# A change to a kernel

A Trainium2 kernel in Tile. Each change is traced through the code before it is run; then its result is given, and at the end why.

## The inputs

From the reference program:

~~~python
D_MODEL = 2048
BATCH = 1
SEQ = 256
DEPTH = 2
CHUNK = 64
N_META = 16
D_FF = 4 * D_MODEL
MIX_WIDTH = D_MODEL
POOL_WIDTH = MIX_WIDTH // 2
POOL_WINDOWS = (2, 4, 8, 16)
POOL_GROUP = POOL_WIDTH // len(POOL_WINDOWS)
SSM_WIDTH = MIX_WIDTH - POOL_WIDTH
SSM_GROUP_CH = 16
SSM_GROUPS = SSM_WIDTH // SSM_GROUP_CH
SSM_STATE = 64
DT_MIN = 0.001
DT_MAX = 0.1
HEAD_DIM = 128
N_HEADS = D_MODEL // HEAD_DIM
N_KV_HEADS = 4
KV_GROUP = N_HEADS // N_KV_HEADS
IDX_HEADS = 16
IDX_DIM = 64
ROPE_THETA = 500000.0
ROPE_FRAC = 4
TOPK_MAX = 256
Q_BLOCK = 128
EPS = 1e-6
N_EVEN = (DEPTH + 1) // 2
N_ODD = DEPTH // 2
Q_W = N_HEADS * HEAD_DIM
KV_W = N_KV_HEADS * HEAD_DIM
IQ_W = IDX_HEADS * IDX_DIM
C_IN_WIDTH = Q_W + 2 * KV_W + IQ_W + IDX_DIM + IDX_HEADS
kernel_name = 'hybrid_pool_s5_dsa_block'
_drawn_inputs = setup_inputs
def setup_inputs(seed: int = 0) -> dict:
    key = jax.random.key(seed)
    ks = jax.random.split(key, 24)
    f32 = jnp.float32
    def nrm(k, shape, s):
        return jax.random.normal(k, shape, f32) * s
    n_idx = jnp.arange(SSM_STATE, dtype=f32)
    return {
        'x': nrm(ks[0], (BATCH, SEQ, D_MODEL), 1.0),
        'meta': nrm(ks[1], (N_META, D_MODEL), 1.0),
        'norm_g': 1.0 + nrm(ks[2], (DEPTH, 4, D_MODEL), 0.02),
        'ab_w_in': nrm(ks[3], (N_EVEN, D_MODEL, MIX_WIDTH), D_MODEL ** -0.5),
        'pool_w': nrm(ks[4], (N_EVEN, len(POOL_WINDOWS), POOL_GROUP, POOL_GROUP), POOL_GROUP ** -0.5),
        'pool_scale': 1.0 + nrm(ks[5], (N_EVEN, POOL_WIDTH), 0.02),
        's5_lambda_re': -0.5 + nrm(ks[6], (N_EVEN, SSM_GROUPS, SSM_STATE), 0.01),
        's5_lambda_im': math.pi * n_idx + nrm(ks[7], (N_EVEN, SSM_GROUPS, SSM_STATE), 0.01),
        's5_log_dt': jax.random.uniform(ks[8], (N_EVEN, SSM_GROUPS), f32, math.log(DT_MIN), math.log(DT_MAX)),
        's5_b_re': nrm(ks[9], (N_EVEN, SSM_GROUPS, SSM_STATE, SSM_GROUP_CH), (2.0 * SSM_GROUP_CH) ** -0.5),
        's5_b_im': nrm(ks[10], (N_EVEN, SSM_GROUPS, SSM_STATE, SSM_GROUP_CH), (2.0 * SSM_GROUP_CH) ** -0.5),
        's5_c_re': nrm(ks[11], (N_EVEN, SSM_GROUPS, SSM_GROUP_CH, SSM_STATE), (2.0 * SSM_STATE) ** -0.5),
        's5_c_im': nrm(ks[12], (N_EVEN, SSM_GROUPS, SSM_GROUP_CH, SSM_STATE), (2.0 * SSM_STATE) ** -0.5),
        's5_d': nrm(ks[13], (N_EVEN, SSM_GROUPS, SSM_GROUP_CH), 1.0),
        's5_w_glu': nrm(ks[14], (N_EVEN, SSM_WIDTH, SSM_WIDTH), SSM_WIDTH ** -0.5),
        'ab_w_out': nrm(ks[15], (N_EVEN, MIX_WIDTH, D_MODEL), MIX_WIDTH ** -0.5),
        'c_w_in': nrm(ks[16], (N_ODD, D_MODEL, C_IN_WIDTH), D_MODEL ** -0.5),
        'c_w_out': nrm(ks[17], (N_ODD, Q_W, D_MODEL), Q_W ** -0.5),
        'mlp_w1': nrm(ks[18], (DEPTH, D_MODEL, D_FF), D_MODEL ** -0.5),
        'mlp_w2': nrm(ks[19], (DEPTH, D_FF, D_MODEL), D_FF ** -0.5),
    }
def setup_inputs(seed=0):
    import zlib
    import numpy as np
    out = dict(_drawn_inputs(seed))
    spreads = {}
    factors = {}
    for name, (base, spread) in spreads.items():
        noise = np.random.default_rng([zlib.crc32(name.encode()), seed]).standard_normal(out[name].shape)
        drawn = base * np.exp(spread * noise) if base else spread * noise
        out[name] = __import__('jax').numpy.asarray(drawn.astype(out[name].dtype))
    for name, factor in factors.items():
        out[name] = (out[name] * factor).astype(out[name].dtype)
    return out
~~~

## The kernel

This version passes the check below. Parts that the changes do not touch are left out, as marked.

~~~python
import math
from contextlib import ExitStack, nullcontext
import numpy as np
import concourse.bass as bass
import concourse.tile as tile
from concourse import mybir
F32 = mybir.dt.float32
F32R = mybir.dt.float32r
I32 = mybir.dt.int32
AF = mybir.ActivationFunctionType
ALU = mybir.AluOpType
AX = mybir.AxisListType.X
MULT, ADD, SUB, MAX = ALU.mult, ALU.add, ALU.subtract, ALU.max
T = 272
D = 2048
META = 16
CHUNK = 64
EPS = 1e-6
NCH = 16
WINDOWS = (2, 4, 8, 16)
L = 8
NK = T // L
NUNIT = 8
TOPK = 64
NH = 16
HD = 128
NEG = -3.0e38
MASKED = 1.0e30
MAGIC = 12582912.0
N_HALF = 684
def f32split(x, bits):
    m, e = math.frexp(x)
    return math.ldexp(math.floor(m * 2 ** bits) / 2 ** bits, e)
class Stream:
    def __init__(self, nc, tc, wall, raw, wp):
        self.nc, self.tc, self.wall, self.raw, self.wp, self.hold = nc, tc, wall, raw, wp, None
        self.plan = []
        self.last = None
        self.marks = []
    def slots(self, pool, bufs, first=True):
        x, y = [(pool, bufs)] * bufs, [(self.wp, 4)] * 4
        self.pools, self.start = x + y if first else y + x, len(self.plan)
    def mark(self, label):
        self.marks.append((label, self.last.ins.name))
    def next(self, what, size=1024, whole=False):
        nc, i = self.nc, len(self.plan)
        self.plan.append(what)
        src = self.raw.tile([128, 1024], F32, name="wraw")
        n = 256 if i == 0 else 1024
        for o in range(0, 1024, n):
            nc.sync.dma_start(out=src[:, o:o + n], in_=self.wall[i][:, o:o + n])
        if whole:
            return src
        if self.hold and i >= self.hold[0]:
            with self.tc.issue_after(self.hold[1]), self.tc.issue_after(self.hold[2]):
                return self.parts(i, src, size)
        return self.parts(i, src, size)
    def parts(self, i, src, size):
        nc = self.nc
        hl, bufs = self.pools[(i - self.start) % len(self.pools)]
        hi = hl.tile([128, 1024], F32R, name="whi", bufs=bufs)
        lo = hl.tile([128, 1024], F32R, name="wlo", bufs=bufs)
        n = 256 if i == 0 else size
        for o in range(0, size, n):
            x = slice(o, o + n)
            nc.scalar.activation(out=hi[:, x], in_=src[:, x], func=AF.Copy)
            nc.vector.tensor_tensor(out=lo[:, x], in0=src[:, x], in1=hi[:, x].bitcast(F32), op=SUB)
        return hi, lo
def build(ctx, nc, tc, A, out, dbg=None, stop=None):
    vec, act, pe, sp, pool = nc.vector, nc.scalar, nc.tensor, nc.sync, nc.gpsimd
    sq = nc.gpsimd
    dbg = dbg or (lambda name, ap: None)
    keep = ctx.enter_context(tc.tile_pool(name="keep", bufs=1))
    resid = ctx.enter_context(tc.tile_pool(name="resid", bufs=2))
    apool = ctx.enter_context(tc.tile_pool(name="apool", bufs=4))
    wr = ctx.enter_context(tc.tile_pool(name="wr", bufs=4))
    small = ctx.enter_context(tc.tile_pool(name="small", bufs=3))
    tmp = ctx.enter_context(tc.tile_pool(name="tmp", bufs=4))
    mm = ctx.enter_context(tc.tile_pool(name="mm", bufs=2, space=bass.MemoryType.PSUM))
    sd = ctx.enter_context(tc.tile_pool(name="sd", bufs=4, space=bass.MemoryType.PSUM))
    dram = ctx.enter_context(tc.tile_pool(name="dram", bufs=1, space=bass.MemoryType.DRAM))
    wp = ctx.enter_context(tc.tile_pool(name="wp", bufs=4))
    st = Stream(nc, tc, A["wall"], wr, wp)
    ones = keep.tile([128, 128], F32, name="ones")
    vec.memset(ones, 1.0)
    eps = keep.tile([128, 1], F32, name="eps")
    vec.memset(eps, EPS)
    act.activation(out=eps, in_=eps, func=AF.Copy)
    g_t = keep.tile([128, 2, 4, NCH], F32, name="g_t")
    act.dma_start(out=g_t, in_=A["gT"])
    h = [resid.tile([128, 8, T], F32, name="h") for _ in range(2)]
    def load_h(c, n=4, queue=sp):
        queue.dma_start(out=h[c // 8][:, c % 8:c % 8 + n, :], in_=A["hT"][:, c:c + n, :])
# ... lines 94 to 96 left out
    ident = keep.tile([128, 128], F32, name="ident")
    spare = keep.tile([128, 1], F32, name="spare")
    vec.memset(spare, 1.0)
    def hx(c, t0=0):
        return h[c // 8][:, c % 8, t0:]
    def hx2(c, k, t0=0):
        return h[c // 8][:, c % 8:c % 8 + k, t0:]
    def pt2():
        return mm.tile([128, 2, 512], F32, name="mm")
    def ps1():
        return sd.tile([128, 512], F32, name="sd")
    def busy(o, k, after=None):
        with tc.high_priority(600):
            for _ in range(k):
                with tc.issue_after(after) if after else nullcontext():
                    after = pe.matmul(out=o[:, 384:512], lhsT=ones, rhs=ones, start=True, stop=True, skip_group_check=True).ins
    class Pair:
        def __init__(self, wide):
            self.t = [pt2()] if wide else [ps1(), ps1()]
        def m(self, i):
            return self.t[0][:, i, :] if len(self.t) == 1 else self.t[i]
        def spans(self, n, o=0):
            if len(self.t) == 1:
                return [(0, 2, self.t[0][:, :, o:o + n])]
            return [(i, 1, x[:, None, o:o + n]) for i, x in enumerate(self.t)]
    def tt(out, in0, in1, op):
        return vec.tensor_tensor(out=out, in0=in0, in1=in1, op=op)
    def soon():
        return tc.high_priority(600)
    def stt(out, in0, scalar, in1, op0, op1):
        return vec.scalar_tensor_tensor(out=out, in0=in0, scalar=scalar, in1=in1, op0=op0, op1=op1)
    def tsc(out, in0, s1, s2, op0, op1=None):
        if op1 is None:
            vec.tensor_scalar(out=out, in0=in0, scalar1=s1, scalar2=None, op0=op0)
        else:
            vec.tensor_scalar(out=out, in0=in0, scalar1=s1, scalar2=s2, op0=op0, op1=op1)
    def copy(out, in_, scale=1.0):
        return act.activation(out=out, in_=in_, func=AF.Copy, scale=scale)
    def split(hi, lo, src):
        copy(hi, src)
        tt(lo, src, hi.bitcast(F32), SUB)
    def three(o, wh, wl, ah, al, first, last):
        pe.matmul(out=o, lhsT=wh, rhs=ah, start=first, stop=False)
        pe.matmul(out=o, lhsT=wh, rhs=al, start=False, stop=False)
        st.last = pe.matmul(out=o, lhsT=wl, rhs=ah, start=False, stop=last)
    def two(o, wh, wl, both, ah, first, last):
        pe.matmul(out=o, lhsT=wh, rhs=both, start=first, stop=False, skip_group_check=True)
        st.last = pe.matmul(out=o[:, :256], lhsT=wl, rhs=ah, start=False, stop=last, skip_group_check=True)
    def linear(name, groups, kcs, actf, n, row0=0, col0=0, before=None, mid=None, m_outer=False,
               wide=None):
        pts = [Pair(i < 2 and not m_outer) for i in range(len(groups))]
        nq = len(kcs) // 4
        def product(pt, w, q, i, m):
            s = slice(i * 256 + m * 128, i * 256 + m * 128 + 128)
            c, ends = kcs[4 * q + i], (q == 0 and i == 0, q == nq - 1 and i == 3)
            if wide:
                two(pt.m(m), w[0][:, s], w[1][:, s], wide(c), actf(c)[0], *ends)
            else:
                three(pt.m(m)[:, :n], w[0][:, s], w[1][:, s], *actf(c), *ends)
        for q in range(nq):
            if before:
                before(q)
            for pt, g in zip(pts, groups):
                w = st.next((name, row0 + q * 512, 4, col0 + g * 256, 256))
                if mid and pt is pts[0]:
                    mid(q)
                for i, m in [(i, m) for m in range(2) for i in range(4)] if m_outer and q == nq - 1 else \
                        [(i, m) for i in range(4) for m in range(2)]:
                    product(pt, w, q, i, m)
        return pts
    class Sums:
        def __init__(self, n, late=2):
            self.n, self.late, self.squares = n, late, []
            self.acc = small.tile([128, T], F32, name="sqacc", bufs=2)
        def add(self, c, src):
            n = self.n
            if c == 0:
                act.activation(out=self.acc[:, :n], in_=src, func=AF.Square)
                return
            sq = tmp.tile([128, T], F32, name="sq", tag="t1", bufs=4)
            act.activation(out=sq[:, :n], in_=src, func=AF.Square)
            if c < NCH - self.late:
                tt(self.acc[:, :n], self.acc[:, :n], sq[:, :n], ADD)
            else:
                self.squares.append(sq)
        def totals(self, w, t0=0, runs=4, ps=None):
            ps = ps or ps1()
            parts = [self.acc] + self.squares
            for j, x in enumerate(parts):
                for i in range(runs):
                    self.end = pe.matmul(out=ps[:w, i:i + 1], lhsT=x[:, t0 + i * w:t0 + i * w + w], rhs=ones[:, 0:1],
                                         start=j == 0 and i == 0, stop=j == len(parts) - 1, skip_group_check=True)
            return ps
    def rstd_from(ps, w, n=4):
        v, s, r, t = (small.tile([128, 4], F32, name=x)[:w, :n] for x in ("nv", "ns", "nr", "nt"))
        act.activation(out=s, in_=ps[:w, :n], func=AF.Sqrt, bias=eps[:w], scale=1.0 / D)
        tsc(v, ps[:w, :n], 1.0 / D, EPS, MULT, ADD)
        vec.reciprocal(out=v, in_=v)
        tt(r, s, v, MULT)
        stt(t, s, -0.5, r, MULT, MULT)
        stt(r, t, 1.5, r, ADD, MULT)
        return r
    def root_table(last):
        with tc.issue_after(last.ins):
            act.activation(out=spare, in_=spare, func=AF.Sqrt)
    def bcast(r, w, ps=None):
        ps = ps or ps1()
        dg = tmp.tile([128, T], F32, name="dg", tag="t1", bufs=4)[:w, :4 * w]
        tt(dg.rearrange("p (i q) -> p i q", i=4), ident[:w, None, :w].to_broadcast([w, 4, w]),
           r[:, :, None].to_broadcast([w, 4, w]), MULT)
        bcast.last = pe.matmul(out=ps[:, :4 * w], lhsT=ones[:w, :], rhs=dg, start=True, stop=True, skip_group_check=True)
        return ps[:, :4 * w]
    def keep_bcast(r, w, ps=None):
        o = small.tile([128, T], F32, name="rb", bufs=2)
        copy(o[:, :4 * w], bcast(r, w, ps))
        return o
    def act_tiles():
        hi = [apool.tile([128, 8, T], F32R, name="a") for _ in range(2)]
        lo = [apool.tile([128, 8, T], F32R, name="a") for _ in range(2)]
        return hi, lo
    def side_by_side():
        x = [apool.tile([128, 8, T], F32R, name="a").rearrange("p (c s) t -> p c s t", s=2) for _ in range(4)]
        return [[y[:, :, s, :] for y in x] for s in range(2)] + [x]
    def chunk(hl, s, c, t0=0, n=None):
        k = 16 // len(hl[s])
        return hl[s][c // k][:, c % k, t0:t0 + (n or T - t0)]
    def acts(hl, t0=0, n=None):
        return lambda c: (chunk(hl, 0, c, t0, n), chunk(hl, 1, c, t0, n))
    def normed_split(layer, i, c, hl, t0=0):
        hi, lo = chunk(hl, 0, c, t0), chunk(hl, 1, c, t0)
        g = g_t[:, layer, i, c:c + 1]
        x = copy(hi, hx(c, t0), scale=g)
        stt(lo, hx(c, t0), g, hi.bitcast(F32), MULT, SUB)
        return x
    def residual(layer, i, mix, sums, t0, after):
        n = T - t0
        bt = ps1()
        ps = sums.totals(n // 4)
# ... lines 235 to 239 left out
        kept = small.tile([128, T], F32, name="rb", bufs=2)[:, :n]
        d = []
        def quarter(q):
            for c in (0, 1, 2) if q == 0 else (4 * q, 4 * q + 2):
# ... lines 244 to 247 left out
                t = tmp.tile([128, 2, T], F32, name="rt", tag="t2", bufs=4)[:, :k, :n]
# ... lines 249 to 256 left out
    def mlp(layer, a, t0, hpool, quarter):
        n = T - t0
        aget = acts(a, t0, n)
        wide = (lambda c: a[2][c // 4][:, c % 4, :, t0:]) if len(a) == 3 else None
        r = []
        sums = Sums(n, 0)
        facc = [resid.tile([128, 8, T], F32, name="acc") for _ in range(2)]
        def fx(c, k):
            return facc[c // 8][:, c % 8:c % 8 + k, :n]
        osums = Sums(n)
        w1, w2 = f"w1_{layer}", f"w2_{layer}"
        def squares(q):
            quarter(q)
            for c in range(max(0, 4 * q - 4), 4 * q):
                sums.add(c, hx(c, t0))
        def last_squares(q):
            if q == 3:
                for c in range(12, 16):
                    sums.add(c, hx(c, t0))
        def taken(g, pt, force=False):
            o = {}
            for (m, k, x), (_, _, y) in zip(pt.spans(n), pt.spans(n, 256 if wide else 0)):
                if force or wide:
                    o[g, m] = tmp.tile([128, 2, T], F32, name="rl", tag="t2", bufs=4)[:, :k, :n]
                    copy(o[g, m], y if wide else x)
                    if wide:
                        tt(o[g, m], o[g, m], x, ADD)
            return o
        def out1(g, pt, raws, fh, fl):
            raws = raws or taken(g, pt)
            for m, k, x in pt.spans(n):
                c = 2 * g + m
                rb = r[0][:, None, :n].to_broadcast([128, k, n])
                rl = raws[g, m] if raws else tmp.tile([128, 2, T], F32, name="rl", tag="t2", bufs=4)[:, :k, :n]
                stt(rl, rl if raws else x, 0.0, rb, MAX, MULT)
                act.activation(out=rl, in_=rl, func=AF.Square)
                split(fh[c // 8][:, c % 8:c % 8 + k, :n], fl[c // 8][:, c % 8:c % 8 + k, :n], rl)
        for b in range(4):
            fh = [hpool.tile([128, 8, T], F32R, name="f") for _ in range(2)]
            fl = [hpool.tile([128, 8, T], F32R, name="f") for _ in range(2)]
# ... lines 297 to 305 left out
                def spread(q):
                    if q == 2:
                        with tc.high_priority(250), tc.issue_after(st.last.ins):
                            r.append(keep_bcast(root, n // 4, ps))
                        for g, pt in zip(gs, pts):
                            out1(g, pt, raws, fh, fl)
# ... lines 312 to 337 left out
        return fx, osums
    def by_tokens(get, pts, name, row, col, qs, t_outer=False):
        ws = [st.next((name, row + 256 * q, 2, col, 512)) for q in qs]
        order = [(j, i, t) for j in range(len(qs)) for i in range(2) for t in range(2)]
        for j, i, t in sorted(order, key=lambda x: x[2]) if t_outer else order:
            (hi, lo), c = ws[j], 2 * qs[j] + i
            ah, al = get(c)
            s, w = slice(128 * t, 128 * t + 128), slice(512 * i, 512 * i + 512)
            three(pts[t], ah[:, s], al[:, s], hi[:, w], lo[:, w], c == 0, c == NCH - 1)
    def tail(b, fget, facc):
        f = [x.rearrange("p c t -> p (c t)")[:, :D] for x in facc]
        if b == 3:
            ht = [apool.tile([128, 8, T], F32, name="a").rearrange("p c t -> p (c t)")[:, :D] for _ in range(2)]
            gb = apool.tile([128, 8, T], F32, name="a").rearrange("p c t -> p (c t)")[:, :D]
# ... lines 352 to 358 left out
        ss = small.tile([128, 2, 4], F32, name="ss", bufs=1)
        for g in range(4):
# ... lines 361 to 368 left out
            for t in range(2):
# ... lines 370 to 374 left out
                if b == 3:
                    sq = tmp.tile([128, 2 * T], F32, name="sq", tag="t2", bufs=4)[:, :512]
                    act.activation(out=sq, in_=x, func=AF.Square, accum_out=ss[:, t, g:g + 1])
                    fg = tmp.tile([128, 2 * T], F32, name="fg", tag="t2", bufs=4)[:, :512] if end else x
# ... lines 379 to 387 left out
    def mixer0(mx):
        a = act_tiles()
        aget = acts(a)
        kd = dram.tile([NUNIT, 128, 15 * 16], F32, name="kd")
        qd = dram.tile([NUNIT, 128, 1024], F32, name="qd")
        lam = mx.tile([128, 3, 32], F32, name="lam")
        Uf = mx.tile([128, 64 * NK + 32], F32, name="U")
        Sf = mx.tile([128, 64 * NK + 32], F32, name="S")
        U, S = (x[:, :64 * NK].rearrange("p (x k) -> p x k", k=NK) for x in (Uf, Sf))
        for x in (Uf, Sf):
            pool.memset(x[:, 64 * NK:], 0.0)
        un = resid.tile([128, 8, T], F32, name="acc")
        w = T // 4
        tags = {"q": 2, "w": 1, "p": 2, "m1": 2, "qq": 2, "ut": 2}
        same = {"qq": "m1", "qr": "q", "yt": "ut", "pwa": "q", "pwb": "w"}
        def st_tile(name):
            tag = same.get(name, name)
            return mx.tile([128, 4 * T if tag == "p" else 1024], F32, name=name, tag=tag, bufs=tags[tag])[:, :1024]
        sums0 = Sums(T, 0)
        def squares(q):
            for c in range(4 * q, 4 * q + 4):
                sums0.add(c, hx(c))
        def prepare(q):
            if q == 0:
                act.dma_start(out=lam, in_=A["lam"])
                sq.dma_start(out=ident, in_=A["ident"])
            for c in range(4 * q, 4 * q + 4):
                normed_split(0, 0, c, a)
            if q:
                squares(q - 1)
        def ahead(q):
            if q < 3:
                load_h(4 * q + 4)
        def u_out(gs, pts):
            for g, pt in zip(gs, pts):
                for m, k, x in pt.spans(T):
                    tt(un[:, 2 * g + m:2 * g + m + k, :], x, rb[:, None, :].to_broadcast([128, k, T]), MULT)
# ... lines 425 to 444 left out
        pw = ssm_powers(mx, lam, st_tile)
        tz = []
        def toeplitz():
            p = len(tz)
            t = resid.tile([128, 8 * T], F32, name="tz", tag="h")[:, :2048].rearrange("p (u g x) -> p u g x", u=2, g=8)
            src = kd[2 * p:2 * p + 2].rearrange("u (g c) x -> c (u g) x", c=16)
            for j in range(L):
                sq.dma_start(out=t[16 * j:16 * j + 16].rearrange("p u g x -> p (u g) x"),
                             in_=src[:, :, 112 - 16 * j:240 - 16 * j])
            tz.append(t)
        work = ssm_tables(mx, pw, st_tile, u_in, U, S, kd, qd, toeplitz)
        count = [0]
        def fill(q):
            if count[0] % 3 == 0:
                next(work)
            count[0] += 1
        for g in (3,):
            u_out([g], linear("ab_in", [g], range(16), aget, T, col0=1024, before=fill))
        st.mark("in_ssm")
        up = resid.tile([128, 8, T], F32, name="acc")
        rc = mx.tile([128, 4, 16], F32, name="rc")
        sq.dma_start(out=rc, in_=A["rcount"])
        psc = mx.tile([128, 8], F32, name="psc")
        sq.dma_start(out=psc, in_=A["pscale"])
        def difference(g, win):
            u = up[:, 2 * g:2 * g + 2, :]
            cur, sh = u, 1
            while sh < win:
                nxt = tmp.tile([128, 2, T], F32, name="win", tag="t2", bufs=4)
                copy(nxt[:, :, :sh], cur[:, :, :sh])
                tt(nxt[:, :, sh:], cur[:, :, sh:], cur[:, :, :T - sh], ADD)
                cur, sh = nxt, sh * 2
            tt(cur[:, :, :16], cur[:, :, :16], rc[:, g:g + 1, :].to_broadcast([128, 2, 16]), MULT)
            stt(u[:, :, 16:], cur[:, :, 16:], 1.0 / win, u[:, :, 16:], MULT, SUB)
            tt(u[:, :, :16], cur[:, :, :16], u[:, :, :16], SUB)
        for g, win in enumerate(WINDOWS):
            pt, = linear("ab_in", [g], range(16), aget, T, before=fill)
            tt(up[:, 2 * g:2 * g + 2, :], pt.t[0][:, :, :T], rb[:, None, :].to_broadcast([128, 2, T]), MULT)
            difference(g, win)
        st.mark("in_pool")
        yp = [apool.tile([128, 8, T], F32R, name="a") for _ in range(2)]
        for g in range(4):
            if g % 2 == 0:
                wp = st.next(("pool", g * 256, 4, 0, 256), whole=True)
            pt = pt2()
            for k in range(2):
                for m in range(2):
                    o = (g % 2) * 512 + k * 256 + m * 128
                    st.last = pe.matmul(out=pt[:, m, :T], lhsT=wp[:, o:o + 128], rhs=up[:, 2 * g + k, :],
                                        start=k == 0, stop=k == 1)
            for m in range(2):
                c = 2 * g + m
                copy(yp[0][:, c, :], pt[:, m, :T], scale=psc[:, c:c + 1])
                stt(yp[1][:, c, :], pt[:, m, :T], psc[:, c:c + 1], yp[0][:, c, :].bitcast(F32), MULT, SUB)
        dbg("yp_hi", yp[0].bitcast(F32))
        st.mark("pool_w")
        g2 = [mx.tile([128, 4 * T], F32, name=f"g2{i}", tag="p", bufs=2).rearrange("p (c t) -> p c t", c=4) for i in range(2)]
        gl = [apool.tile([128, 8, T], F32R, name="a") for _ in range(2)]
        mix = [resid.tile([128, 8, T], F32, name="acc") for _ in range(2)]
        yget = lambda c: (yp[0][:, c, :], yp[1][:, c, :])
        def rest():
            for _ in work:
                yield
            yield from y_out(mx, pw, st_tile, Uf, Sf, S, toeplitz, tz, qd, gl, g2, turned)
        turned = []
        outs = rest()
        for g in range(8):
            pt, = linear("ab_out", [g], range(8), yget, T, before=lambda q: next(outs, None))
            copy(mix[g // 4][:, (2 * g) % 8:(2 * g) % 8 + 2, :], pt.t[0][:, :, :T])
        for _ in outs:
            pass
        st.mark("out1")
        ys = [apool.tile([128, 8, T], F32R, name="a") for _ in range(2)]
        gget = lambda c: (gl[0][:, c, :], gl[1][:, c, :])
        for gs in ([0, 1, 2], [3]):
            with tc.issue_after(turned[0]):
                pts = linear("glu", gs, range(8), gget, T)
            for g, pt in zip(gs, pts):
                for m, k, x in pt.spans(T):
                    c = slice(2 * g + m, 2 * g + m + k)
                    w2 = tmp.tile([128, 2, T], F32, name="rl", tag="t2", bufs=4)[:, :k]
# ... lines 526 to 533 left out
        h[:] = [resid.tile([128, 8, T], F32, name="h") for _ in range(2)]
        for q in range(4):
            load_h(4 * q)
        sums = Sums(T)
# ... lines 538 to 547 left out
    def ssm_powers(mx, lam, st_tile):
        space = [st_tile("pwa"), st_tile("pwb")]
        n = [0]
        def t(dt=F32, w=32):
            if (n[0] % 1024) + w > 1024:
                n[0] += 1024 - n[0] % 1024
            x = space[n[0] // 1024][:, n[0] % 1024:n[0] % 1024 + w]
            n[0] += w
            return x.bitcast(dt) if dt != F32 else x
# ... lines 557 to 608 left out
        def floor_half(o, x):
            tsc(o, x, 0.5, -0.25, MULT, ADD)
            tsc(o, o, MAGIC, None, ADD)
            tsc(o, o, MAGIC, None, SUB)
# ... lines 613 to 639 left out
        vec.reciprocal(out=den, in_=den)
# ... lines 641 to 648 left out
        f1 = mx.tile([128, 32, 2], F32, name="f1")
        f2 = mx.tile([128, 32, 2], F32, name="f2")
# ... lines 651 to 673 left out
        ard = mx.tile([128, 32, 2, 9], F32, name="ard")
        aix = mx.tile([128, 32, 2, 9], F32, name="aix")
        for i in range(2):
            vec.tensor_copy(ard[:, :, i, :], pr)
        vec.tensor_copy(aix[:, :, 0, :], pi)
        tsc(aix[:, :, 1, :], pi, -1.0, None, MULT)
        return f1, f2, ard, aix
    def ssm_tables(mx, pw, st_tile, u_in, U, S, kd, qd, toeplitz):
        f1, f2, ard, aix = pw
        kp = [mx.tile([128, 15 * 16], F32, name=f"kp{i}") for i in range(2)]
        xb = [mx.tile([128, 8, 2, 16], F32, name=f"xb{i}") for i in range(2)]
        for i in range(2):
            pool.memset(kp[i][:, :112], 0.0)
            pool.memset(xb[i], 0.0)
        sh = [128, 8, 8, 16]
        dk = mx.tile([128, NUNIT, 16], F32, name="dk")
        sq.dma_start(out=dk, in_=A["dk"])
        vec.memset(S[:, :, 0], 0.0)
        def first(i):
            bc = mx.tile([128, 528], F32, name="bc", tag="bc", bufs=2)[:, :512].rearrange("p (x a c) -> p x a c", x=4, a=8)
# ... lines 694 to 697 left out
            x1 = mx.tile([128, 8, 16], F32, name="x1", bufs=2)
            x2 = mx.tile([128, 8, 16], F32, name="x2", bufs=2)
# ... lines 700 to 726 left out
            return x1, x2, ad, ax
        def second(i, x1, x2, ad, ax):
            p, w = st_tile("p"), st_tile("w")
            p4, w4 = (x.rearrange("p (a j c) -> p a j c", a=8, j=8) for x in (p, w))
# ... lines 731 to 734 left out
                m1 = st_tile("m1")
# ... lines 736 to 750 left out
        for i in range(NUNIT):
# ... lines 752 to 755 left out
            if i in (3, 5):
                toeplitz()
            yield
    def y_out(mx, pw, st_tile, Uf, Sf, S, toeplitz, tz, qd, gl, g2, turned):
        a8, x8 = pw[2][:, :, :, 8], pw[3][:, :, :, 8]
        qs = {}
        def load(i):
            qs[i] = st_tile("qr" if i % 2 else "qq")
            sq.dma_start(out=qs[i], in_=qd[i])
        def sums_of(p):
            yt = st_tile("yt")
            pc = [ps1(), ps1()]
            def at(u, g):
                return pc[g % 2][64 * u:64 * u + 64, 128 * (g // 2):128 * (g // 2) + 128]
            for g in range(8):
                for u in range(2):
                    x = NK * (16 * p + 8 * u + g)
                    pe.matmul(out=at(u, g), lhsT=Uf[:, x:x + 64], rhs=tz[p][:, u, g, :],
                              start=g < 2, stop=False, skip_group_check=True)
            for a in range(4):
                for r in range(2):
                    for g in range(2):
                        for u in range(2):
                            half = slice(64 * g, 64 * g + 64)
                            x = NK * (16 * p + 8 * u + 2 * a + r)
                            last = pe.matmul(out=at(u, 2 * a + g), lhsT=Sf[half, x:x + 64],
                                             rhs=qs[2 * p + u][half, 256 * a + 128 * r:256 * a + 128 * r + 128],
                                             start=False, stop=r == 1, skip_group_check=True)
            v = yt.rearrange("p (j g c) -> p g j c", g=8, j=L)
            for x in range(2):
                copy(v[:, x::2], pc[x].rearrange("p (a j c) -> p a j c", a=4, j=L))
            return yt, last.ins
        def turned_back(p, yt):
            n = 64 + NK
            y = tmp.tile([128, 2, T], F32, name="y", tag="t2", bufs=4)
            for x in range(2):
                pd = ps1()
                for j in range(4):
                    o = 128 * (4 * x + j)
                    last = pe.transpose(pd[:, n * j:n * j + n], yt[:n, o:o + 128], ident[:n, :n])
                for u in range(2):
                    (copy if u else vec.tensor_copy)(
                        y[:, u].rearrange("p (k j) -> p j k", j=L)[:, 4 * x:4 * x + 4, :],
                        pd[:, :4 * n].rearrange("p (j k) -> p j k", k=n)[:, :, 64 * u:64 * u + NK])
            w = tmp.tile([128, 2, T], F32, name="w", tag="t2", bufs=4)
            act.activation(out=w, in_=y, func=AF.Square)
            tsc(w, w, 0.044715, 1.0, MULT, ADD)
            tt(w, w, y, MULT)
            act.activation(out=w, in_=w, func=AF.Tanh, scale=math.sqrt(2.0 / math.pi))
            i = 2 * p
            z = g2[i // 4][:, i % 4:i % 4 + 2, :]
            stt(z, w, 1.0, y, ADD, MULT)
            copy(gl[0][:, i:i + 2, :], z, scale=0.5)
            stt(gl[1][:, i:i + 2, :], z, 0.5, gl[0][:, i:i + 2, :].bitcast(F32), MULT, SUB)
            return last.ins
        for k in range(2, NK):
            hp = S[:, :, k - 1].rearrange("p (a r) -> p a r", r=2)
            hk = S[:, :, k].rearrange("p (a r) -> p a r", r=2)
            w1 = mx.tile([128, 32, 2], F32, name="w1", bufs=2)
            w2 = mx.tile([128, 32, 2], F32, name="w2", bufs=2)
            tt(w1, a8, hp, MULT)
            tt(w2, x8, hp[:, :, ::-1], MULT)
            tt(hk, hk, w1, ADD)
            tt(hk, hk, w2, ADD)
            if k == 16:
                for i in range(4):
                    load(i)
                for _ in range(2):
                    toeplitz()
            if k % 4 == 0:
                yield
        yield
        end, yts = None, []
        for step in range(NUNIT // 2 + 1):
            with soon():
                if step < NUNIT // 2:
                    if step + 2 < NUNIT // 2:
                        load(2 * step + 4)
                        load(2 * step + 5)
                    with tc.issue_after(end) if end else nullcontext():
                        yt, end = sums_of(step)
                    yts.append(yt)
                    yield
                if step:
                    with tc.issue_after(end):
                        end = turned_back(step - 1, yts[step - 1])
                    yield
        turned.append(end)
    def mixer1(a, at, quarter):
        aget = acts(a)
        scale = HD ** -0.5
        nkeys = (META + 128, T)
        first = (0, META + 128)
        gs = [0, 1, 2]
        sums = Sums(T, 0)
        def squares(q):
            quarter(q)
            for c in range(max(0, 4 * q - 4), 4 * q):
                sums.add(c, hx(c))
        def last_squares(q):
            if q == 3:
                for c in range(12, 16):
                    sums.add(c, hx(c))
        pts = linear("c_in", gs, range(16), aget, T, col0=2048, before=squares, mid=last_squares)
        rbank, xbank = ps1(), ps1()
        with tc.high_priority(250):
            root = rstd_from(sums.totals(T // 4, ps=rbank), T // 4)
        xk = xbank[:, :T]
        def index_keys(x):
            hi, lo = st.next(("c_in", 1024 * x, 8, 4096, 80), 640)
            for i in range(8):
                ah, al = aget(8 * x + i)
                three(xk[:80, :], hi[:, 80 * i:80 * i + 80], lo[:, 80 * i:80 * i + 80], ah, al,
                      x == 0 and i == 0, x == 1 and i == 7)
        index_keys(0)
        with tc.high_priority(250), tc.issue_after(st.last.ins):
            rb = keep_bcast(root, T // 4, rbank)
        slot = resid.tile([128, 8 * T], F32, name="acc")
        K = slot[:, :4 * T].rearrange("p (h t) -> p h t", h=4)
        bias = slot[:, 4 * T:6 * T].rearrange("p (q t) -> p q t", q=2)
        KI = slot[:, 6 * T:7 * T]
        V = at.tile([128, 3, 512], F32, name="V")
        rk = at.tile([32, 4, T], F32, name="rk", tag="xs", bufs=2)
        sp.dma_start(out=rk, in_=A["rope_k"])
        rp = at.tile([128, 2, 2, 24], F32, name="rp")
        sp.dma_start(out=rp, in_=A["rope_q"])
        def kv_out(g, pt):
            for m, k, x in pt.spans(T):
                rbb = rb[:, None, :].to_broadcast([128, k, T])
                if g < 2:
                    tt(K[:, 2 * g + m:2 * g + m + k, :], x, rbb, MULT)
                    continue
                vt = tmp.tile([128, 2, T], F32, name="vt", tag="t2", bufs=4)[:, :k]
                tt(vt, x, rbb, MULT)
                for i in range(k):
                    pv = ps1()
                    for c in range(3):
                        n = min(128, T - 128 * c)
                        pe.transpose(pv[:n, 128 * c:128 * c + 128], vt[:, i, 128 * c:128 * c + n], ident)
                    o = 256 * (g - 2) + 128 * (m + i)
                    copy(V[:, 0:2, o:o + 128], pv[:, 0:256].rearrange("p (c d) -> p c d", c=2))
                    copy(V[:16, 2, o:o + 128], pv[:16, 256:384])
        for g, pt in zip(gs, pts):
            kv_out(g, pt)
        index_keys(1)
        rq = small.tile([128, 2], F32, name="rq", bufs=1)
        vec.tensor_copy(rq, rstd_from(sums.totals(128, META, 2), 128, 2))
        tt(KI[0:64], xk[0:64, :], rb[0:64], MULT)
        tt(KI[64:80], xk[64:80, :], rb[64:80], MULT)
        sw = at.tile([32, 4, T], F32, name="sw", tag="xs", bufs=2)
        vec.stream_shuffle(out=sw, in_=K[0:32], mask=[(i + 16) % 32 for i in range(32)])
        tt(sw, sw, rk[:, 1:2, :].to_broadcast([32, 4, T]), MULT)
        tt(K[0:32], K[0:32], rk[:, 0:1, :].to_broadcast([32, 4, T]), MULT)
        tt(K[0:32], K[0:32], sw, ADD)
        sk = at.tile([32, 4, T], F32, name="sk", tag="xs", bufs=2)[:, 0, :]
        vec.stream_shuffle(out=sk, in_=KI[0:32], mask=[(i + 8) % 16 if i < 16 else i for i in range(32)])
# ... lines 912 to 914 left out
        wi = small.tile([128, 2, 16], F32, name="wi", bufs=1)
        pw = ps1()
# ... lines 917 to 920 left out
        def queries(col, hd, r0, nh):
# ... lines 922 to 935 left out
            x = at.tile([128, 2, 512], F32, name="xs", tag="xs", bufs=2)
# ... lines 937 to 942 left out
            w = at.tile([128, 4, 2, nh, half], F32, name="rw", tag="rw")
# ... lines 944 to 950 left out
        QI = resid.tile([128, 8, T], F32, name="acc")
# ... lines 952 to 962 left out
        for hh in range(16):
            s = slice(64 * (hh % 2), 64 * (hh % 2) + 64)
            rl = tmp.tile([128, 2 * T], F32, name="rl", tag="t2", bufs=4)
# ... lines 966 to 977 left out
        mk = tmp.tile([128, 2, T], F32, name="mk", tag="t2", bufs=4)
        sp.dma_start(out=mk, in_=A["mask"])
        wk = tmp.tile([128, 2, T], F32, name="wk", tag="t2", bufs=4)
        for t in range(2):
# ... lines 982 to 985 left out
            for r in range(TOPK // 8):
                m8 = small.tile([128, 8], F32, name="m8", bufs=2)
# ... lines 988 to 992 left out
        ao = [at.tile([128, 2, 256], F32R, name="ao", bufs=16) for _ in range(NH)]
        qts, lgs, pts = {}, {}, {}
        def project(g):
            for x in queries(512 * g, 128, 0, 4):
                yield
            for i in range(4):
                pq = ps1()
                for t in range(2):
                    pe.transpose(pq[:, 128 * t:128 * t + 128], x[:, t, 128 * i:128 * i + 128], ident)
                qt = at.tile([128, 256], F32, name="qt", bufs=5)
                copy(qt, pq[:, :256])
                qts[4 * g + i] = qt
        def weigh(hh):
            qt, kv = qts[hh], hh // 4
            lg = tmp.tile([128, 2, T], F32, name="lg", tag="t2", bufs=4)
            sm = small.tile([128, 2, 4], F32, name="sm")
# ... lines 1009 to 1022 left out
        def turned(hh):
            lg = lgs.pop(hh)
            p0 = tmp.tile([128, 384], F32, name="p0", tag="t2", bufs=4)
            p1 = at.tile([16, 128], F32, name="p1", bufs=3)
# ... lines 1027 to 1036 left out
        def attend(hh):
            (p0, p1), kv = pts.pop(hh), hh // 4
            po = ps1()
            o = slice(128 * kv, 128 * kv + 128)
            pe.matmul(out=po[:, 0:256], lhsT=V[:, 0, o], rhs=p0[:, 0:256], start=True, stop=False)
            pe.matmul(out=po[:, 128:256], lhsT=V[:, 1, o], rhs=p0[:, 256:384], start=False, stop=False)
            pe.matmul(out=po[:, 64:128], lhsT=V[:16, 1, o], rhs=p1[:, 0:64], start=False, stop=False)
            pe.matmul(out=po[:, 192:256], lhsT=V[:16, 2, o], rhs=p1[:, 64:128], start=False, stop=True)
            hi, lo = ao[hh][:, 0], ao[hh][:, 1]
            copy(hi, po[:, :256])
            tt(lo, po[:, :256], hi.bitcast(F32), SUB)
        pt, = linear("c_in", [3], range(16), aget, T, col0=2048)
        first_queries = project(0)
        for _ in range(3):
# ... lines 1051 to 1053 left out
        for _ in first_queries:
# ... lines 1055 to 1072 left out
        mix = [resid.tile([128, 8, T], F32, name="acc") for _ in range(2)]
        sums = Sums(256)
# ... lines 1075 to 1089 left out
    def to_next(layer, i, a, t0=0):
        return lambda c: normed_split(layer, i, c, a, t0)
    def scope(name, bufs):
        return tc.tile_pool(name=name, bufs=bufs, reuse_waits="tile")
    with scope("mx", 1) as mx:
        st.slots(mx, 0)
        mix, sums = mixer0(mx)
# ... lines 1097 to 1100 left out
        f, sums = mlp(0, a, 0, hp, quarter)
# ... lines 1102 to 1105 left out
        mix, sums = mixer1(a, at, quarter)
# ... lines 1107 to 1112 left out
def pair_layout(x):
    g, n = x.shape[:2]
    r = x.reshape((g // 2, 2 * n) + x.shape[2:])
    return np.moveaxis(r, 1, 0)
# ... lines 1117 to 1145 left out
    for half in (16, 8):
# ... lines 1147 to 1168 left out
def matrices(x):
    m = {"ab_in": x["ab_w_in"][0], "ab_out": x["ab_w_out"][0], "glu": x["s5_w_glu"][0],
         "pool": x["pool_w"][0].reshape(1024, 256), "c_in": x["c_w_in"][0], "c_out": x["c_w_out"][0]}
    for i in range(2):
        m[f"w1_{i}"] = x["mlp_w1"][i]
        m[f"w2_{i}"] = x["mlp_w2"][i]
    return m
def pack(plan, x):
    m = matrices(x)
    wall = np.zeros((len(plan), 128, 1024), np.float32)
    for i, (name, row, nk, col, nc) in enumerate(plan):
        w = m[name][row:row + 128 * nk, col:col + nc].reshape(nk, 128, nc)
        wall[i, :, :nk * nc] = w.transpose(1, 0, 2).reshape(128, nk * nc)
    return wall
def kernel(**inputs):
# ... lines 1184 to 1189 left out
    A = {k: nc.dram_tensor(k, v.shape, F32, kind="ExternalInput").ap() for k, v in arrays.items()}
    A["wall"] = nc.dram_tensor("wall", (N_HALF, 128, 1024), F32, kind="ExternalInput").ap()
    out = nc.dram_tensor("out", (T - META, D), F32, kind="ExternalOutput").ap()
# ... lines 1193 to 1199 left out
~~~

## The check

Each version is built for the chip and then run in the instruction-level simulator with its race detector on. The run must end, and the outputs must be finite and agree with the reference within bounds. A version can fail by a data race, a semaphore race, a deadlock, NaN or inf, wrong values, a read of memory that it has not written, or a refusal by the build. The simulator fills memory that was never written with NaN and refuses most reads of bytes that still belong to an earlier tile. Tile gives a tile its slot at its first write; tiles of one tag take their slots in the order in which the code first writes them, while other ready work may be reordered; a deadlock over slots is found when the kernel is built.

## Change 1, to the kernel above

~~~diff
--- before.py
+++ after.py
@@ -27,7 +27,7 @@
 NEG = -3.0e38
 MASKED = 1.0e30
 MAGIC = 12582912.0
-N_HALF = 684
+N_HALF = 686
 def f32split(x, bits):
     m, e = math.frexp(x)
     return math.ldexp(math.floor(m * 2 ** bits) / 2 ** bits, e)
@@ -449,8 +449,8 @@
             t = resid.tile([128, 8 * T], F32, name="tz", tag="h")[:, :2048].rearrange("p (u g x) -> p u g x", u=2, g=8)
             src = kd[2 * p:2 * p + 2].rearrange("u (g c) x -> c (u g) x", c=16)
             for j in range(L):
-                sq.dma_start(out=t[16 * j:16 * j + 16].rearrange("p u g x -> p (u g) x"),
-                             in_=src[:, :, 112 - 16 * j:240 - 16 * j])
+                toeplitz.last = sq.dma_start(out=t[16 * j:16 * j + 16].rearrange("p u g x -> p (u g) x"),
+                                             in_=src[:, :, 112 - 16 * j:240 - 16 * j]).ins
             tz.append(t)
         work = ssm_tables(mx, pw, st_tile, u_in, U, S, kd, qd, toeplitz)
         count = [0]
@@ -477,25 +477,27 @@
             tt(cur[:, :, :16], cur[:, :, :16], rc[:, g:g + 1, :].to_broadcast([128, 2, 16]), MULT)
             stt(u[:, :, 16:], cur[:, :, 16:], 1.0 / win, u[:, :, 16:], MULT, SUB)
             tt(u[:, :, :16], cur[:, :, :16], u[:, :, :16], SUB)
-        for g, win in enumerate(WINDOWS):
-            pt, = linear("ab_in", [g], range(16), aget, T, before=fill)
-            tt(up[:, 2 * g:2 * g + 2, :], pt.t[0][:, :, :T], rb[:, None, :].to_broadcast([128, 2, T]), MULT)
-            difference(g, win)
-        st.mark("in_pool")
         yp = [apool.tile([128, 8, T], F32R, name="a") for _ in range(2)]
-        for g in range(4):
-            if g % 2 == 0:
-                wp = st.next(("pool", g * 256, 4, 0, 256), whole=True)
+        def pooled(g):
+            wp = st.next(("pool", g * 256, 2, 0, 256), whole=True)
             pt = pt2()
             for k in range(2):
                 for m in range(2):
-                    o = (g % 2) * 512 + k * 256 + m * 128
+                    o = k * 256 + m * 128
                     st.last = pe.matmul(out=pt[:, m, :T], lhsT=wp[:, o:o + 128], rhs=up[:, 2 * g + k, :],
                                         start=k == 0, stop=k == 1)
             for m in range(2):
                 c = 2 * g + m
                 copy(yp[0][:, c, :], pt[:, m, :T], scale=psc[:, c:c + 1])
                 stt(yp[1][:, c, :], pt[:, m, :T], psc[:, c:c + 1], yp[0][:, c, :].bitcast(F32), MULT, SUB)
+        for g, win in enumerate(WINDOWS):
+            pt, = linear("ab_in", [g], range(16), aget, T, before=fill)
+            tt(up[:, 2 * g:2 * g + 2, :], pt.t[0][:, :, :T], rb[:, None, :].to_broadcast([128, 2, T]), MULT)
+            difference(g, win)
+            if g:
+                with tc.issue_after(st.last.ins):
+                    pooled(g - 1)
+        st.mark("in_pool")
         dbg("yp_hi", yp[0].bitcast(F32))
         st.mark("pool_w")
         g2 = [mx.tile([128, 4 * T], F32, name=f"g2{i}", tag="p", bufs=2).rearrange("p (c t) -> p c t", c=4) for i in range(2)]
@@ -505,11 +507,17 @@
         def rest():
             for _ in work:
                 yield
-            yield from y_out(mx, pw, st_tile, Uf, Sf, S, toeplitz, tz, qd, gl, g2, turned)
-        turned = []
+            yield from y_out(mx, pw, st_tile, Uf, Sf, S, toeplitz, tz, qd, gl, g2, turned, anchor)
+        turned, anchor = [], []
         outs = rest()
+        def between(q):
+            if q == 1 and g == 0:
+                pooled(3)
+            if q == 0 and g == 7:
+                anchor.append(st.last.ins)
+            next(outs, None)
         for g in range(8):
-            pt, = linear("ab_out", [g], range(8), yget, T, before=lambda q: next(outs, None))
+            pt, = linear("ab_out", [g], range(8), yget, T, before=between)
             copy(mix[g // 4][:, (2 * g) % 8:(2 * g) % 8 + 2, :], pt.t[0][:, :, :T])
         for _ in outs:
             pass
@@ -677,9 +685,17 @@
             vec.tensor_copy(ard[:, :, i, :], pr)
         vec.tensor_copy(aix[:, :, 0, :], pi)
         tsc(aix[:, :, 1, :], pi, -1.0, None, MULT)
-        return f1, f2, ard, aix
+        steps = [(ard[:, :, :, 8], aix[:, :, :, 8])]
+        for i in range(3):
+            (r, x), (r2, x2, w) = steps[-1], (mx.tile([128, 32, 2], F32, name=f"step{i}{j}") for j in range(3))
+            tt(r2, r, r, MULT)
+            tt(w, x, x, MULT)
+            tt(r2, r2, w, SUB)
+            stt(x2, r, 2.0, x, MULT, MULT)
+            steps.append((r2, x2))
+        return f1, f2, ard, aix, steps
     def ssm_tables(mx, pw, st_tile, u_in, U, S, kd, qd, toeplitz):
-        f1, f2, ard, aix = pw
+        f1, f2, ard, aix, _ = pw
         kp = [mx.tile([128, 15 * 16], F32, name=f"kp{i}") for i in range(2)]
         xb = [mx.tile([128, 8, 2, 16], F32, name=f"xb{i}") for i in range(2)]
         for i in range(2):
@@ -756,29 +772,31 @@
             if i in (3, 5):
                 toeplitz()
             yield
-    def y_out(mx, pw, st_tile, Uf, Sf, S, toeplitz, tz, qd, gl, g2, turned):
-        a8, x8 = pw[2][:, :, :, 8], pw[3][:, :, :, 8]
+    def y_out(mx, pw, st_tile, Uf, Sf, S, toeplitz, tz, qd, gl, g2, turned, anchor):
         qs = {}
         def load(i):
             qs[i] = st_tile("qr" if i % 2 else "qq")
             sq.dma_start(out=qs[i], in_=qd[i])
-        def sums_of(p):
-            yt = st_tile("yt")
-            pc = [ps1(), ps1()]
-            def at(u, g):
-                return pc[g % 2][64 * u:64 * u + 64, 128 * (g // 2):128 * (g // 2) + 128]
+        pcs = {}
+        def at(p, u, g):
+            return pcs[p][g % 2][64 * u:64 * u + 64, 128 * (g // 2):128 * (g // 2) + 128]
+        def own(p):
+            pcs[p] = [ps1(), ps1()]
             for g in range(8):
                 for u in range(2):
                     x = NK * (16 * p + 8 * u + g)
-                    pe.matmul(out=at(u, g), lhsT=Uf[:, x:x + 64], rhs=tz[p][:, u, g, :],
-                              start=g < 2, stop=False, skip_group_check=True)
+                    last = pe.matmul(out=at(p, u, g), lhsT=Uf[:, x:x + 64], rhs=tz[p][:, u, g, :],
+                                     start=g < 2, stop=False, skip_group_check=True)
+            return last.ins
+        def carried(p):
+            yt, pc = st_tile("yt"), pcs[p]
             for a in range(4):
                 for r in range(2):
                     for g in range(2):
                         for u in range(2):
                             half = slice(64 * g, 64 * g + 64)
                             x = NK * (16 * p + 8 * u + 2 * a + r)
-                            last = pe.matmul(out=at(u, 2 * a + g), lhsT=Sf[half, x:x + 64],
+                            last = pe.matmul(out=at(p, u, 2 * a + g), lhsT=Sf[half, x:x + 64],
                                              rhs=qs[2 * p + u][half, 256 * a + 128 * r:256 * a + 128 * r + 128],
                                              start=False, stop=r == 1, skip_group_check=True)
             v = yt.rearrange("p (j g c) -> p g j c", g=8, j=L)
@@ -808,36 +826,51 @@
             copy(gl[0][:, i:i + 2, :], z, scale=0.5)
             stt(gl[1][:, i:i + 2, :], z, 0.5, gl[0][:, i:i + 2, :].bitcast(F32), MULT, SUB)
             return last.ins
-        for k in range(2, NK):
-            hp = S[:, :, k - 1].rearrange("p (a r) -> p a r", r=2)
-            hk = S[:, :, k].rearrange("p (a r) -> p a r", r=2)
-            w1 = mx.tile([128, 32, 2], F32, name="w1", bufs=2)
-            w2 = mx.tile([128, 32, 2], F32, name="w2", bufs=2)
-            tt(w1, a8, hp, MULT)
-            tt(w2, x8, hp[:, :, ::-1], MULT)
-            tt(hk, hk, w1, ADD)
-            tt(hk, hk, w2, ADD)
-            if k == 16:
-                for i in range(4):
-                    load(i)
-                for _ in range(2):
-                    toeplitz()
-            if k % 4 == 0:
-                yield
-        yield
-        end, yts = None, []
+        Sr = S.rearrange("p (a r) k -> p a r k", r=2)
+        def onward(step, to, frm):
+            r, x = step
+            n = len(range(*to.indices(NK)))
+            w1, w2 = (st_tile(y)[:, :64 * n].rearrange("p (a r k) -> p a r k", a=32, r=2) for y in ("w", "yt"))
+            shape = [128, 32, 2, n]
+            tt(w1, r[:, :, :, None].to_broadcast(shape), Sr[:, :, :, frm], MULT)
+            tt(w2, x[:, :, :, None].to_broadcast(shape), Sr[:, :, ::-1, frm], MULT)
+            tt(Sr[:, :, :, to], Sr[:, :, :, to], w1, ADD)
+            tt(Sr[:, :, :, to], Sr[:, :, :, to], w2, ADD)
+        s8, s16, s32, s64 = pw[4]
+        for i in range(4):
+            load(i)
+        for p in range(2):
+            own(p)
+            toeplitz()
+        for step, to, frm in ((s8, slice(2, 33, 2), slice(1, 32, 2)), (s16, slice(4, 33, 4), slice(2, 31, 4)),
+                              (s32, slice(8, 33, 8), slice(4, 29, 8)), (s64, slice(16, 17), slice(8, 9)),
+                              (s64, slice(24, 25), slice(16, 17)), (s64, slice(32, 33), slice(24, 25)),
+                              (s32, slice(12, 29, 8), slice(8, 25, 8)), (s16, slice(6, 31, 4), slice(4, 29, 4)),
+                              (s8, slice(3, 34, 2), slice(2, 33, 2))):
+            with soon():
+                onward(step, to, frm)
+            yield
+        while not anchor:
+            yield
+        end, yts = anchor[0], []
+        def behind():
+            return tc.issue_after(end)
         for step in range(NUNIT // 2 + 1):
             with soon():
                 if step < NUNIT // 2:
+                    if step > 1:
+                        with behind():
+                            end = own(step)
                     if step + 2 < NUNIT // 2:
-                        load(2 * step + 4)
-                        load(2 * step + 5)
-                    with tc.issue_after(end) if end else nullcontext():
-                        yt, end = sums_of(step)
+                        with tc.issue_after(toeplitz.last):
+                            load(2 * step + 4)
+                            load(2 * step + 5)
+                    with behind():
+                        yt, end = carried(step)
                     yts.append(yt)
                     yield
                 if step:
-                    with tc.issue_after(end):
+                    with behind():
                         end = turned_back(step - 1, yts[step - 1])
                     yield
         turned.append(end)
@@ -858,18 +891,17 @@
                     sums.add(c, hx(c))
         pts = linear("c_in", gs, range(16), aget, T, col0=2048, before=squares, mid=last_squares)
         rbank, xbank = ps1(), ps1()
-        with tc.high_priority(250):
-            root = rstd_from(sums.totals(T // 4, ps=rbank), T // 4)
-        xk = xbank[:, :T]
+        xk, root = xbank[:, :T], []
         def index_keys(x):
             hi, lo = st.next(("c_in", 1024 * x, 8, 4096, 80), 640)
             for i in range(8):
+                if x == 0 and i == 4:
+                    with tc.high_priority(250), tc.issue_after(st.last.ins):
+                        root.append(rstd_from(sums.totals(T // 4, ps=rbank), T // 4))
                 ah, al = aget(8 * x + i)
                 three(xk[:80, :], hi[:, 80 * i:80 * i + 80], lo[:, 80 * i:80 * i + 80], ah, al,
                       x == 0 and i == 0, x == 1 and i == 7)
         index_keys(0)
-        with tc.high_priority(250), tc.issue_after(st.last.ins):
-            rb = keep_bcast(root, T // 4, rbank)
         slot = resid.tile([128, 8 * T], F32, name="acc")
         K = slot[:, :4 * T].rearrange("p (h t) -> p h t", h=4)
         bias = slot[:, 4 * T:6 * T].rearrange("p (q t) -> p q t", q=2)
@@ -895,11 +927,13 @@
                     o = 256 * (g - 2) + 128 * (m + i)
                     copy(V[:, 0:2, o:o + 128], pv[:, 0:256].rearrange("p (c d) -> p c d", c=2))
                     copy(V[:16, 2, o:o + 128], pv[:16, 256:384])
+        index_keys(1)
+        with tc.high_priority(250), tc.issue_after(st.last.ins):
+            rb = keep_bcast(root[0], T // 4, rbank)
+        rq = small.tile([128, 2], F32, name="rq", bufs=1)
+        vec.tensor_copy(rq, rstd_from(sums.totals(128, META, 2), 128, 2))
         for g, pt in zip(gs, pts):
             kv_out(g, pt)
-        index_keys(1)
-        rq = small.tile([128, 2], F32, name="rq", bufs=1)
-        vec.tensor_copy(rq, rstd_from(sums.totals(128, META, 2), 128, 2))
         tt(KI[0:64], xk[0:64, :], rb[0:64], MULT)
         tt(KI[64:80], xk[64:80, :], rb[64:80], MULT)
         sw = at.tile([32, 4, T], F32, name="sw", tag="xs", bufs=2)
~~~

### Trace

1. The diff, hunk by hunk.
   - `N_HALF` goes from 684 to 686, which is the first dim of `wall`.
   - `toeplitz.last` keeps the instruction of the last DMA into `tz` (tag `h`).
   - `yp` (tag `a` of `apool`, bufs 4) is created before the windows loop. `pooled(g)` takes one stream piece per group and one `mm` tile. Groups 0 to 2 run inside the loop.
   - `between` calls `pooled(3)` inside `ab_out`, and it fills `anchor`.
   - `ssm_powers` returns `steps`, with nine new [128, 32, 2] tiles in `mx`.
   - `sums_of` becomes `own` and `carried`, on `sd` tiles.
   - The serial scan of `S` over k becomes nine strided `onward` steps, with scratch in tags `w` and `ut`.
   - `mixer1` moves `root`, `rb`, `rq` and `index_keys(1)`, on `sd` tiles.

2. The count of pieces. The old loop took a pool piece at g = 0 and g = 2, which is 2. `pooled` takes one at each of g = 0 to 3, which is 4. The growth is 2 and 684 + 2 = 686. The piece `("pool", g * 256, 2, 0, 256)` packs 2 × 256 = 512 columns, and the largest `o` is 256 + 128, so it reads columns up to 512. This closes.

3. Who writes `yp` before `ab_out` reads it? At q = 0 `ab_out` reads chunks 0 to 3, which come from `pooled(0)` and `pooled(1)`. At q = 1 it reads chunks 4 to 7, from `pooled(2)` and from `pooled(3)`, which is called in `before` at q = 1 and g = 0. The name `g` in `between` is `mixer0`'s loop variable, so it is 0 there. The data order closes.

4. Which slots does `yp` get? `a = act_tiles()` makes two `hi` and two `lo` tiles with name "a" in `apool`, whose bufs is 4, so all four slots are full. `yp` is two more tiles of the same tag. In the old code `yp` was first written after the last `linear("ab_in", ...)`, when every read of `a` had been written in the code. Now `copy(yp[0][:, c, :], ...)` of `pooled(0)` stands in the iteration g = 1, with L2 and L3 (the `linear` calls of g = 2 and 3) still to read `aget`. L3 covers `range(16)` and reads chunks 0 to 7 and 8 to 15 of both `hi` and `lo`, so none of the four tiles can be released before L3's matmuls. The first write of `yp[0]` must therefore come after L3 has read at least its first eight chunks. Can L3 proceed without `yp`?

5. The PSUM slots of L3. A `linear` call with one group and without `m_outer` makes `Pair(True)`, which is `pt2()`, tag `mm`, bufs 2. `pooled` also calls `pt2()`. First writes in code order are L0, L1, P0, L2, P1, L3, P2.
   - L0 takes slot 0 and L1 takes slot 1. L0's slot is freed by the `tt` into `up`.
   - P0 takes slot 0. Its tile is read by the `copy` and `stt` into `yp`, so it stays held until `yp` has slots.
   - L1 is evacuated by its `tt` into `up`, which needs no `a` slot. L2 takes slot 1 and is evacuated the same way.
   - P1 needs a tile. Slot 0 is held by P0, so it takes slot 1 after L2. Its readers are also writes to `yp`.
   - L3 needs a tile. Both slots are held by P0 and P1.

6. The cycle is then: `yp[0]`'s first write waits for an `a` slot; an `a` slot waits for L3's matmuls; L3's first matmul waits for an `mm` slot; the `mm` slots wait for the evacuations of P0 and P1, which write `yp`.
   - Could reordering give L3 its tile before P1? Tiles of one tag are first written in code order, and P1's first matmul stands before L3's.
   - P1's matmuls also carry only an edge to L2's last matmul, so nothing holds them back.
   - Could an `sd` tile serve instead? `Pair(i < 2 and not m_outer)` with i = 0 is wide, so no.
   - Could `a` have been freed by left-out lines? The printed `linear("ab_in", [g], range(16), aget, T, before=fill)` reads it in every trip.
   No line breaks the cycle.

7. The scan. NK = 34, so `slice(2, 33, 2)` has 16 columns, and 64 × 16 = 1024 fills `st_tile` exactly. The step to 4, 8, .., 32 reads 2, 6, .., 30, eight each. Columns 8, 16, 24, 32 read 4, 12, 20, 28. Then 16, 24, 32 are done in turn with `s64`, then 12, 20, 28 from 8, 16, 24, then 6, 10, .., 30 from 4, .., 28 (seven), then 3, .., 33 from 2, .., 32 (16). Each write range is disjoint from its read range. The squares are r² − x² and 2rx, and the sign in `aix` carries through. The recurrence is kept.

8. The generator. `fill` runs 4 + 16 = 20 times and advances `work` at counts 0, 3, .., 18, which is 7 of its 16 yields. `rest` spends nine `next` calls on the other nine, then nine on `onward`, the last two of them in `for _ in outs`. `anchor` is filled at the fifteenth call (g = 7, q = 0) before `next`, so `while not anchor` ends.

9. `own(0)` and `own(1)` hold all four `sd` banks until `carried`. Between them `ab_out` uses only `mm`, and `turned_back(0)` comes after `carried(0)` has freed two banks. `toeplitz()` for p = 2 follows `own(0)`, whose matmuls release `tz[0]`. This closes.

10. In `mixer1` the third pair, `rbank` and `xbank` fill `sd`. The `ps1()` of `rq` comes after `keep_bcast`, the last reader of `rbank`, so a slot frees. `rb` is written before `kv_out` reads it. The new tiles in `mx` cost 9 × 256 bytes, with four `w1`/`w2` buffers removed, so growth is small and the total cannot be formed from the printed lines.

11. Weighing. The scan, the anchor and the `mixer1` moves close. The early first write of `yp`, with all four `a` slots still owed to L3 and both `mm` tiles held by P0 and P1, forms a cycle on every schedule. It is a cycle over slots, so the build should find it before any value is computed. The forecast is a deadlock.

Verdict before the run: it deadlocks (chance of passing: 4 in 100).

### Result

The version deadlocked.

~~~text
DeadlockException: Deadlock detected!
Tile a_987 (needed by I-1343, InstActivation from kernel.py::134) is waiting for a slot of tag 'a' (without tag= or offset=, a tile's tag is its name) of pool 'apool' (bufs=4); all of that tag's slots are held by a_102, a_103, a_104, a_105.
Tile whi_1834 (needed by I-1836, InstActivation from kernel.py::66) is waiting for a slot of tag 'whi' (without tag= or offset=, a tile's tag is its name) of pool 'wp' (bufs=4); all of that tag's slots are held by whi_1583, whi_1613, whi_1672, whi_1702.
Tile mm_1580 (needed by I-1587, InstMatmult from kernel.py::139) is waiting for a slot of tag 'mm' (without tag= or offset=, a tile's tag is its name) of pool 'mm' (bufs=2); all of that tag's slots are held by mm_1338, mm_1571.
Tile wraw_1993 (needed by I-1994, InstDMACopy from kernel.py::51) is waiting for a slot of tag 'wraw' (without tag= or offset=, a tile's tag is its name) of pool 'wr' (bufs=4); all of that tag's slots are held by wraw_1746, wraw_1832, wraw_1862, wraw_1902.
Tile h_3364 (needed by I-3366, InstDMACopy from kernel.py::93) is waiting for a slot of tag 'h' (without tag= or offset=, a tile's tag is its name) of pool 'resid' (bufs=2); all of that tag's slots are held by tz_2508, tz_2535.
Tile qq_2815 (needed by I-2816, InstDMACopy from kernel.py::779) is waiting for a slot of tag 'm1' of pool 'mx' (bufs=2); all of that tag's slots are held by qq_2482, qq_2486.
Tile qr_2817 (needed by I-2818, InstDMACopy from kernel.py::779) is waiting for a slot of tag 'q' of pool 'mx' (bufs=2); all of that tag's slots are held by qr_2484, qr_2488.
If the tiles on a line above must be live at the same time, raise bufs= for their tag or give some of them another tag.
  line 1227, in kernel: with tile.TileContext(nc) as tc, ExitStack() as ctx:
~~~

## Trying a fix

Steps 4 to 6 found it: a_987 is `yp[0]`, facing a_102 to a_105 of `act_tiles`; mm_1580 is the g = 3 accumulator, facing mm_1338 and mm_1571 from `pooled(0)` and `pooled(1)`. Their `yp` writes must follow the last `ab_in` call.

~~~diff
--- before.py
+++ after.py
@@ -495,7 +495,7 @@
             tt(up[:, 2 * g:2 * g + 2, :], pt.t[0][:, :, :T], rb[:, None, :].to_broadcast([128, 2, T]), MULT)
             difference(g, win)
-            if g:
-                with tc.issue_after(st.last.ins):
-                    pooled(g - 1)
+        for g in range(3):
+            with tc.issue_after(st.last.ins):
+                pooled(g)
         st.mark("in_pool")
         dbg("yp_hi", yp[0].bitcast(F32))
~~~

All reads of the four `a` tiles now precede `yp`, and the g = 3 accumulator precedes every pool accumulator, so the cycle is gone. Groups 0 to 2 still stand before `ab_out` and group 3 inside it; the piece count stays 686. The waits for `h`, `m1` and `q` slots look like consequences, since `carried` and `own` release them. The `mx` growth and the left-out lines remain the risk, as does a fault in the untested scan. Chance of passing: 80 in 100.

The patched version passed the check.

The pass confirms that the ring is gone and shows no second fault; it was not run on a chip. The patch cures the fault for the check, but gives up placing the group 0 and 1 products between the `ab_in` calls; `pooled(3)` stays inside `ab_out`. The cause's "must follow the last `ab_in` call" is too strong: chunks 0 to 7 are last read at q = 1 of that call, which frees two of the four tiles. No run tried writes placed there.

## Why change 1 failed

The rule that decides the case is in the check's statement of Tile: a slot is given at a tile's first write, and the tiles of one tag are first written in code order. So the last `linear` cannot take its `mm` tile ahead of `pooled(1)`.

Before the change, the `yp` writes stood behind the whole windows loop. The last `ab_in` call, which reads all of `a`, then had its `mm` tile ahead of any pool tile.

On a chip. The build stops while the instructions are being ordered, so no program exists and nothing reaches a chip.

The trace in hindsight. The forecast of the trace was right, and steps 4 to 6 decided it. One slip stands in step 6: "carry only an edge to L2's last matmul". P1's matmuls also read `up` after `difference(1)` and the `wp` piece brought by its DMA. Neither depends on L3, so the ring stands. These counts recompute: 20 `fill` calls, 7 advances, the fifteenth call for the anchor, 1024 scratch columns.

The patched version keeps the four pool pieces with 686, the scan, the anchor, `own` and `carried`, and the `mixer1` moves. Its pass settles the doubts of steps 7 to 10 for the check. Step 7's "The recurrence is kept" leaned on `ssm_powers`, partly left out.

To carry over. When the first write of a tile whose tag is full is moved ahead of later readers of the tiles that fill it, follow the tiles, in PSUM or SBUF, that stay held until that write can run. If they use up a tag that those readers need, the build finds a ring.
